# A change to a kernel

A Trainium2 kernel in Tile. Each change is traced through the code before it is run; then its result is given, and at the end why.

## The inputs

From the reference program:

~~~python
D_MODEL = 2048
BATCH = 1
SEQ = 256
DEPTH = 2
D_MIX = D_MODEL
D_SSM = D_MIX // 2
D_ATTN = D_MIX - D_SSM
SSM_GROUP = 16
N_SSM_GROUPS = D_SSM // SSM_GROUP
SSM_STATE = 64
ATTN_HEAD_DIM = 64
ATTN_V_DIM = 2 * ATTN_HEAD_DIM
N_ATTN_HEADS = D_ATTN // ATTN_V_DIM
QK_WIDTH = N_ATTN_HEADS * 2 * ATTN_HEAD_DIM
ROT_DIM = ATTN_HEAD_DIM // 4
ROPE_THETA = 500000.0
Q_BLOCK = 128
DT_MIN = 0.001
DT_MAX = 0.1
LN_EPS = 1e-5
RMS_EPS = 1e-5
DEEPNORM_ALPHA = (2.0 * DEPTH) ** 0.25
DEEPNORM_BETA = (8.0 * DEPTH) ** -0.25
PROJ_SIZES = (D_SSM, D_SSM, QK_WIDTH, QK_WIDTH, D_ATTN, D_ATTN)
D_IN_PROJ = sum(PROJ_SIZES)
PROJ_SPLITS = tuple(int(s) for s in np.cumsum(PROJ_SIZES)[:-1])
kernel_name = "hymba_s5_diffattn_deepnorm_encoder"
~~~

The reference program's inputs, by name, type and shape:

~~~text
x: float32 [1, 256, 2048]
ln_emb_g: float32 [2048]
ln_emb_b: float32 [2048]
w_in: float32 [2, 2048, 6144]
ssm_lam_re: float32 [2, 2, 64, 64]
ssm_lam_im: float32 [2, 2, 64, 64]
ssm_log_step: float32 [2, 2, 64]
ssm_b_re: float32 [2, 2, 64, 64, 16]
ssm_b_im: float32 [2, 2, 64, 64, 16]
ssm_c_re: float32 [2, 2, 64, 16, 64]
ssm_c_im: float32 [2, 2, 64, 16, 64]
ssm_d: float32 [2, 1024]
w_glu: float32 [2, 1024, 1024]
b_glu: float32 [2, 1024]
lambda_q1: float32 [2, 64]
lambda_k1: float32 [2, 64]
lambda_q2: float32 [2, 64]
lambda_k2: float32 [2, 64]
attn_norm_g: float32 [2, 128]
w_out: float32 [2, 2048, 2048]
ln_g: float32 [2, 2048]
ln_b: float32 [2, 2048]
~~~

## The kernel

This version passes the check below.

~~~python
import math
from contextlib import ExitStack
import concourse.bass as bass
import concourse.tile as tile
from concourse import mybir
from concourse._compat import with_exitstack
F32 = mybir.dt.float32
F32R = mybir.dt.float32r
AF = mybir.ActivationFunctionType
ALU = mybir.AluOpType
AX = mybir.AxisListType
D = 2048
S = 256
DEPTH = 2
G = 64
NK = 64
NH = 8
KT = 4
EPS = 1e-5
ALPHA = (2.0 * DEPTH) ** 0.25
TWO_PI = 2.0 * math.pi
MAGIC = 12582912.0
CW1 = 6.28125
CW2 = 1.9350051879882812e-3
CW3 = 3.0199159819567529e-7
C_ID, C_SEL, C_EYE, C_MF, C_MB, C_COS, C_SIN, C_HP, C_W = 0, 128, 192, 208, 209, 210, 466, 722, 723
RAW_BUFS = 4
SPLIT_AHEAD = 2
BUDGET = 1.45
@with_exitstack
def kernel_body(
    ctx: ExitStack,
    tc: tile.TileContext,
    x: bass.AP,
    ln_emb_g: bass.AP,
    ln_emb_b: bass.AP,
    w_in: bass.AP,
    ssm_lam_re: bass.AP,
    ssm_lam_im: bass.AP,
    ssm_log_step: bass.AP,
    ssm_b_re: bass.AP,
    ssm_b_im: bass.AP,
    ssm_c_re: bass.AP,
    ssm_c_im: bass.AP,
    ssm_d: bass.AP,
    w_glu: bass.AP,
    b_glu: bass.AP,
    lambda_q1: bass.AP,
    lambda_k1: bass.AP,
    lambda_q2: bass.AP,
    lambda_k2: bass.AP,
    attn_norm_g: bass.AP,
    w_out: bass.AP,
    ln_g: bass.AP,
    ln_b: bass.AP,
    consts: bass.AP,
    out: bass.AP,
):
    nc = tc.nc
    V, A, PE, GP, SY = nc.vector, nc.scalar, nc.tensor, nc.gpsimd, nc.sync
    mult, add, sub = ALU.mult, ALU.add, ALU.subtract
    sb = ctx.enter_context(tc.tile_pool(name="sb", bufs=1))
    pp = ctx.enter_context(tc.tile_pool(name="pp", bufs=1, space=bass.MemoryType.PSUM))
    def T(shape, tag, bufs=1, dt=F32):
        return sb.tile(shape, dt, tag=tag, name=tag, bufs=bufs)
    def PS(shape, tag, bufs):
        return pp.tile(shape, F32, tag=tag, name=tag, bufs=bufs)
    def tp_bank(shape):
        return PS(shape, "tp", 2)
    def ss_bank(shape):
        return PS(shape, "ss", 2)
    cst = T([128, C_W], "cst")
    SY.dma_start(cst, consts)
    ident = cst[:, C_ID:C_ID + 128]
    sel = cst[:, C_SEL:C_SEL + 64]
    eye = cst[:, C_EYE:C_EYE + 16]
    maskf = cst[:, C_MF:C_MF + 1]
    maskb = cst[:, C_MB:C_MB + 1]
    cos = cst[:, C_COS:C_COS + 256]
    sin = cst[:, C_SIN:C_SIN + 256]
    halfpi = cst[:, C_HP:C_HP + 1]
    mhalf = T([128, 2], "mhalf")
    GP.memset(mhalf, -0.5)
    xv = x[0].rearrange("(k j) d -> j k d", j=4)
    ov = out[0].rearrange("(k j) d -> j k d", j=4)
    xres = tc.dram_tile([S, D], F32, name="xres")
    rpart = tc.dram_tile([S, D], F32, name="rpart")
    u_dr = tc.dram_tile([1024, S], F32, name="u_dr")
    y_dr = tc.dram_tile([1024, S], F32, name="y_dr")
    tab_dr = tc.dram_tile([128, 5, 256], F32, name="tab_dr")
    tabs = {}
    jobs = []
    for l in range(DEPTH):
        for s in range(4):
            jobs += [(l, "in", 0, s), (l, "in", 1, s)]
        order = [2, 3]
        for hp in range(4):
            order += [8 + hp, 12 + hp, 16 + hp]
        order += list(range(20, 24)) + list(range(4, 8))
        for cb in order:
            jobs += [(l, "in", cb, s) for s in range(4)]
        for cb in range(8):
            jobs += [(l, "out", cb, 2), (l, "out", cb, 3)]
        for cb in range(4):
            jobs += [(l, "glu", cb, 0), (l, "glu", cb, 1)]
        for cb in range(8):
            jobs += [(l, "out", cb, 0), (l, "out", cb, 1)]
    raws, split = {}, {}
    def load(i):
        if i >= len(jobs):
            return
        l, kind, cb, s = jobs[i]
        src = {"in": w_in, "glu": w_glu, "out": w_out}[kind][l]
        raw = T([128, KT, 256], "raw", RAW_BUFS)
        SY.dma_start(
            raw,
            src[s * KT * 128:(s + 1) * KT * 128, cb * 256:(cb + 1) * 256].rearrange("(k p) c -> p k c", p=128),
        )
        raws[i] = raw
    def do_split(i):
        if i >= len(jobs):
            return
        raw = raws.pop(i)
        wh = T([128, KT, 256], "wh", SPLIT_AHEAD + 1, F32R)
        wl = T([128, KT, 256], "wl", SPLIT_AHEAD + 1, F32R)
        A.copy(wh, raw)
        V.tensor_tensor(wl, raw, wh.bitcast(F32), sub)
        split[i] = (wh, wl)
    def mm3(o, lh, ll, rh, rl, first, last):
        PE.matmul(o, lhsT=lh, rhs=rh, start=first, stop=False, skip_group_check=True)
        PE.matmul(o, lhsT=lh, rhs=rl, start=False, stop=False, skip_group_check=True)
        PE.matmul(o, lhsT=ll, rhs=rh, start=False, stop=last, skip_group_check=True)
    class Pair:
        def __init__(self):
            self.h = [T([128, 8, 256], f"xh{i}", 1, F32R) for i in range(1)]
            self.l = [T([128, 8, 256], f"xl{i}", 1, F32R) for i in range(1)]
        def more(self):
            self.h.append(T([128, 8, 256], "xh1", 1, F32R))
            self.l.append(T([128, 8, 256], "xl1", 1, F32R))
        def hi(self, kt):
            return self.h[kt // 8][:, kt % 8]
        def lo(self, kt):
            return self.l[kt // 8][:, kt % 8]
    def ln_tiles():
        h = T([128, 16 * 65 * 8], "H")
        r = h[:, 0:4096].rearrange("p (i d) -> p i d", i=2)
        return r, h[:, 4096:6144], h[:, 6144:8192]
    def load_gb(gt, bt, gsrc, bsrc):
        SY.dma_start(gt, gsrc.unsqueeze(0).to_broadcast([128, D]))
        SY.dma_start(bt, bsrc.unsqueeze(0).to_broadcast([128, D]))
    def ln_stats(r, i, c, st):
        V.bn_stats(st[:, i, c, :], r[:, i, c * 512:(c + 1) * 512])
    def ln_finish(r, gt, bt, st, dst):
        ms, rs = [], []
        for i in range(2):
            mv = T([128, 2], "mv", 2)
            V.bn_aggr(mv, st[:, i].rearrange("p c s -> p (c s)"))
            rstd = T([128, 1], "rstd", 2)
            GP.tensor_scalar(rstd, mv[:, 1:2], EPS, None, add)
            GP.tensor_tensor(rstd, rstd, mhalf[:, 0:1], ALU.pow)
            ms.append(mv)
            rs.append(rstd)
        X = None
        if dst is None:
            X = Pair()
            X.more()
        for c in range(4):
            cs = slice(c * 512, (c + 1) * 512)
            for i in range(2):
                V.scalar_tensor_tensor(r[:, i, cs], r[:, i, cs], ms[i][:, 0:1], gt[:, cs], sub, mult)
                V.scalar_tensor_tensor(r[:, i, cs], r[:, i, cs], rs[i], bt[:, cs], mult, add)
            if dst is None:
                SY.dma_start(xres[:, cs].rearrange("(i p) d -> p i d", p=128), r[:, :, cs])
                for k2 in range(2):
                    t = tp_bank([128, 2, 256])
                    for k in range(2):
                        kt = c * 4 + k2 * 2 + k
                        for i in range(2):
                            PE.transpose(t[:, k, i * 128:(i + 1) * 128], r[:, i, kt * 128:(kt + 1) * 128], ident)
                    kt = c * 4 + k2 * 2
                    h, lo_ = X.h[kt // 8][:, kt % 8:kt % 8 + 2], X.l[kt // 8][:, kt % 8:kt % 8 + 2]
                    A.copy(h, t)
                    V.tensor_tensor(lo_, t, h.bitcast(F32), sub)
            else:
                for j in range(4):
                    SY.dma_start(dst[j][:, cs], r[64 * (j % 2):64 * (j % 2) + 64, j // 2, cs])
        return X
    def ssm_tables():
        W = T([128, 14, 128], "a8", 3)
        tab = T([128, 16, 128], "a8", 3)
        lr, li, zr, zi, n, t0, sn, cn, ar, ai, nr, cr, ci, t1 = [W[:, i, :] for i in range(14)]
        ls = T([128, 2], "p_ls")
        for l in range(2):
            ps = slice(64 * l, 64 * l + 64)
            SY.dma_start(lr[ps].rearrange("g (d p) -> g d p", d=2), ssm_lam_re[l].rearrange("d g p -> g d p"))
            SY.dma_start(li[ps].rearrange("g (d p) -> g d p", d=2), ssm_lam_im[l].rearrange("d g p -> g d p"))
            for d in range(2):
                SY.dma_start(ls[ps, d:d + 1], ssm_log_step[l, d].unsqueeze(1))
        step = T([128, 2], "p_st")
        A.activation(step, ls, AF.Exp)
        for d in range(2):
            dsl = slice(64 * d, 64 * d + 64)
            V.tensor_scalar(zr[:, dsl], lr[:, dsl], step[:, d:d + 1], None, mult)
            V.tensor_scalar(zi[:, dsl], li[:, dsl], step[:, d:d + 1], None, mult)
        mag = t1
        A.activation(mag, zr, AF.Exp)
        V.tensor_scalar(n, zi, 1.0 / TWO_PI, MAGIC, mult, add)
        V.tensor_scalar(n, n, MAGIC, None, sub)
        for cw in (CW1, CW2, CW3):
            V.scalar_tensor_tensor(zi, n, -cw, zi, mult, add)
        V.tensor_scalar(zi, zi, 3.1415925, -3.1415925, ALU.min, ALU.max)
        A.activation(sn, zi, AF.Sin)
        A.activation(t0, zi, AF.Abs)
        A.activation(cn, t0, AF.Sin, bias=halfpi, scale=-1.0)
        V.tensor_tensor(ar, mag, cn, mult)
        V.tensor_tensor(ai, mag, sn, mult)
        V.tensor_scalar(nr, ar, 1.0, None, sub)
        den = zr
        V.tensor_tensor(den, lr, lr, mult)
        V.tensor_tensor(t0, li, li, mult)
        V.tensor_tensor(den, den, t0, add)
        V.tensor_tensor(cr, nr, lr, mult)
        V.tensor_tensor(t0, ai, li, mult)
        V.tensor_tensor(cr, cr, t0, add)
        V.tensor_tensor(ci, ai, lr, mult)
        V.tensor_tensor(t0, nr, li, mult)
        V.tensor_tensor(ci, ci, t0, sub)
        V.reciprocal(den, den)
        V.tensor_tensor(tab[:, 0, :], cr, den, mult)
        V.tensor_tensor(tab[:, 4, :], ci, den, mult)
        def cmul(dr, di, pr, pi, qr, qi):
            V.tensor_tensor(dr, pr, qr, mult)
            V.tensor_tensor(t0, pi, qi, mult)
            V.tensor_tensor(dr, dr, t0, sub)
            V.tensor_tensor(di, pr, qi, mult)
            V.tensor_tensor(t0, pi, qr, mult)
            V.tensor_tensor(di, di, t0, add)
        for m in range(1, 4):
            cmul(tab[:, m, :], tab[:, 4 + m, :], tab[:, m - 1, :], tab[:, 3 + m, :], ar, ai)
        V.tensor_copy(tab[:, 8, :], ar)
        V.tensor_copy(tab[:, 12, :], ai)
        for m in range(1, 4):
            cmul(tab[:, 8 + m, :], tab[:, 12 + m, :], tab[:, 7 + m, :], tab[:, 11 + m, :], ar, ai)
        for l in range(2):
            tt = T([128, 5, 256], "tab" if l == 0 else "kx")
            tv = tt[:, 0:4, :].rearrange("p t (g j) -> p t g j", j=4)
            lv = tt[:, 4, :].rearrange("p (v o r g) -> p v o r g", v=2, o=16, r=2)
            ls_ = slice(64 * l, 64 * l + 64)
            for q in range(4):
                t = tp_bank([128, 4, 64])
                for j in range(4):
                    PE.transpose(t[:, j, :], tab[ls_, 4 * q + j, :], ident[ls_, ls_])
                for half in range(2):
                    hs = slice(64 * half, 64 * half + 64)
                    src = t[hs].rearrange("p j g -> p g j")
                    if (half == 0) == (q < 2):
                        src = src[:, :, ::-1]
                    A.copy(tv[hs, q], src)
                if q >= 2:
                    src = t[:, 3, :].rearrange("p (o g) -> p o g", g=4)
                    A.copy(lv[:, q - 2, :, 0, :], src)
                    A.mul(lv[:, q - 2, :, 1, :], src, 1.0 if q == 2 else -1.0)
            if l == 0:
                tabs[0] = tt
            else:
                SY.dma_start(tab_dr, tt)
    cz = [T([128, 2, 8, 32], f"cz{i}") for i in range(2)]
    lt = [T([128, 8, 4, 16], f"lt{i}") for i in range(1)]
    for t in cz + lt:
        GP.memset(t, 0.0)
    class Ssm:
        pass
    ssm = {}
    def ssm_load(l):
        z = ssm[l] = Ssm()
        z.ublocks = 0
        if l == 0:
            z.tab = tabs[0]
        else:
            z.tab = T([128, 5, 256], "tab")
            SY.dma_start(z.tab, tab_dr)
        nat = T([128, 2, 1024], "a8", 3)
        for ri, src in enumerate((ssm_b_re, ssm_b_im)):
            SY.dma_start(nat[64 * ri:64 * ri + 64], src[l].rearrange("d g p c -> g d (p c)"))
        cn = T([128, 2, 8, 128], "a8", 3)
        for ri, src in enumerate((ssm_c_re, ssm_c_im)):
            for d in range(2):
                SY.dma_start(
                    cn[:, ri, :, 64 * d:64 * d + 64],
                    src[l, d].rearrange("(o g) c p -> (g c) o p", o=8),
                )
        z.dd = T([128, 16], "dd")
        GP.memset(z.dd, 0.0)
        for gi in range(4):
            SY.dma_start(
                z.dd[32 * gi:32 * gi + 16, :],
                ssm_d[l].rearrange("(q g c) -> g c q", g=4, c=16)[gi],
            )
        yield 0.0, 2
        z.B = T([128, 2, 64, 16], "bh")
        z.C = T([128, 2, 64, 16], "c8")
        natv = nat.rearrange("q d (p c) -> q (d p) c", c=16)
        Bv = z.B.rearrange("p r g c -> p (r g) c")
        for q in range(4):
            t = tp_bank([128, 4, 128])
            for c in range(4):
                PE.transpose(t[:, c, :], natv[:, :, 4 * q + c], ident)
            A.copy(Bv[:, :, 4 * q:4 * q + 4], t.rearrange("p c g -> p g c"))
            yield 0.0, 1
        Cv = z.C.rearrange("p r (o g) c -> p r o (g c)", o=8)
        for ri in range(2):
            for q in range(2):
                t = tp_bank([128, 4, 128])
                for o in range(4):
                    PE.transpose(t[:, o, :], cn[:, ri, 4 * q + o, :], ident)
                A.mul(Cv[:, ri, 4 * q:4 * q + 4, :], t, 1.0 if ri == 0 else -1.0)
                yield 0.0, 1
    def part(w, z, o, tr, M, m0, m1, op, r):
        gs = slice(8 * o, 8 * o + 8)
        x2 = T([128, 8, 4, 16], "x2")
        for dst, a, m in ((x2, tr + 1, m1), (w[:, r], tr, m0)):
            t = z.tab[:, a, 32 * o:32 * o + 32].rearrange("p (g j) -> p g j", j=4)
            V.tensor_tensor(dst, t.unsqueeze(3).to_broadcast([128, 8, 4, 16]),
                            M[:, m, gs, :].unsqueeze(2).to_broadcast([128, 8, 4, 16]), mult)
        V.tensor_tensor(w[:, r], w[:, r], x2, op)
    def ssm_in(l):
        z = ssm[l]
        z.H = T([128, 16 * 65 * 8], "H").rearrange("p (q k r g) -> p q k r g", q=16, r=2, g=4)
        z.kx = T([128, 16, 7, 16], "kx")
        z.U = T([128, 32, 64], "a8", 3)
        ws = {}
        def wt(o, ri):
            return z.H[:, 2 * o + ri, 0:64].rearrange("p k r g -> p (k r g)").rearrange("p (a b) -> p a b", a=4)
        def trans(o, ri):
            t = tp_bank([128, 4, 128])
            for pr in range(4):
                PE.transpose(t[:, pr, :], ws[o][:, ri, 2 * pr:2 * pr + 2].rearrange("p g j c -> p (g j c)"), ident)
            A.copy(wt(o, ri), t)
        def kernels(o):
            w, c_ = ws[o], cz[o % 2]
            k_ps = tp_bank([128, 2, 64])
            for g in range(8):
                for ri in range(2):
                    gi = g % 4
                    PE.matmul(k_ps[32 * gi:32 * gi + 32, g // 4, :], lhsT=c_[:, ri, g, :],
                              rhs=w[:, ri, g].rearrange("p j c -> p (j c)"),
                              start=ri == 0, stop=ri == 1, tile_position=(0, 32 * gi))
            kx = z.kx[:, 2 * o:2 * o + 2].rearrange("p q m c -> p q (m c)")
            A.activation(kx[:, :, 0:64], k_ps, AF.Copy, scale=maskf)
            A.activation(kx[:, :, 64:112], k_ps[:, :, 16:64], AF.Copy, scale=maskb)
            V.scalar_tensor_tensor(kx[:, :, 48:64], k_ps[:, :, 0:16], maskb, kx[:, :, 48:64], mult, add)
        def states(o):
            ps = []
            for g2 in range(2):
                rows = slice(64 * g2, 64 * g2 + 64)
                s_ = ss_bank([128, 2, 4, 64])
                ps.append(s_)
                for ri in range(2):
                    w = wt(o, ri)
                    for pr in range(4):
                        u = z.U[rows, 4 * o + pr, :]
                        for d in range(2):
                            ds = slice(64 * d, 64 * d + 64)
                            PE.matmul(s_[ds, ri, pr, :], lhsT=w[rows, pr, ds],
                                      rhs=u if d == 0 else u[:, ::-1], start=True, stop=True)
            for g2 in range(2):
                for q in range(2):
                    A.copy(z.H[:, 2 * o + q, 1:65, :, g2::2].rearrange("p k r g -> p r g k"),
                           ps[g2][:, :, 2 * q:2 * q + 2, :])
        done = 0
        for o in range(10):
            if o < 8:
                w = ws[o] = T([128, 2, 8, 4, 16], "w4", 2)
                part(w, z, o, 0, z.B, 0, 1, sub, 0)
                gs = slice(8 * o, 8 * o + 8)
                GP.tensor_copy(cz[o % 2][0:64, :, :, 0:16], z.C[0:64, :, gs, :])
                GP.tensor_copy(cz[o % 2][64:128, :, :, 16:32], z.C[64:128, :, gs, :])
            if 0 < o <= 8:
                trans(o - 1, 1)
                kernels(o - 1)
            yield 1.8, 1
            if o < 8:
                part(ws[o], z, o, 0, z.B, 1, 0, add, 1)
                trans(o, 0)
            while done < o and done < 2 * z.ublocks:
                states(done)
                done += 1
                yield 1.8 if done == 1 else 0.3, 1
            if o == 8:
                kd = z.kx[:, :, 3, :]
                t = T([128, 16, 16], "x2")
                V.tensor_tensor(t, eye.unsqueeze(1).to_broadcast([128, 16, 16]),
                                z.dd.unsqueeze(2).to_broadcast([128, 16, 16]), mult)
                V.tensor_tensor(kd, kd, t, add)
            yield 1.8, 1
        while done < 8:
            if done < 2 * z.ublocks:
                states(done)
                done += 1
            yield 0.1, 1
        GP.memset(z.H[:, :, 0], 0.0)
    def ssm_scan(l):
        z = ssm[l]
        lam = z.tab[:, 4, :].rearrange("p (v q e) -> p v q e", v=2, q=16)
        for s in range(1, 64):
            h = z.H[:, :, s].rearrange("p q r g -> p q (r g)")
            nx = z.H[:, :, s + 1]
            a = T([128, 2, 16, 2, 4], "sa", 2)
            V.tensor_tensor(a.rearrange("p v q r g -> p v q (r g)"), lam,
                            h.unsqueeze(1).to_broadcast([128, 2, 16, 8]), mult)
            V.tensor_tensor(a[:, 0], a[:, 0], nx, add)
            V.tensor_tensor(nx, a[:, 0], a[:, 1, :, ::-1, :], add)
            yield 0.72, 0
    def ssm_out(l):
        z = ssm[l]
        y4s = {}
        hcs = T([128, 2, 2, 2, 4, 64], "bh")
        z.yT = z.yh = None
        selv = sel.rearrange("p (a b c) -> p a b c", a=2, b=2)
        ws = {}
        lps = {}
        def toep(o):
            lp = tp_bank([128, 2, 4, 2, 16])
            for q in range(2):
                kx = z.kx[:, 2 * o + q].rearrange("p m c -> p (m c)")
                for j in range(4):
                    for g2 in range(2):
                        PE.matmul(lp[64 * g2:64 * g2 + 64, q, j], lhsT=kx[:, 16 * (3 - j):16 * (3 - j) + 64],
                                  rhs=selv[:, :, g2, :], start=True, stop=True)
            for q in range(2):
                for g2 in range(2):
                    rows = slice(64 * g2, 64 * g2 + 64)
                    A.copy(lt[0][rows, 4 * q + g2:4 * q + 4:2], lp[rows, q].rearrange("p j g c -> p g j c"))
        def outputs(o):
            yp = ss_bank([128, 4, 64])
            w, hc = ws[o], hcs[:, o % 2]
            for g in range(8):
                dst = yp[64 * (g % 2):64 * (g % 2) + 64, g // 2, :]
                for ri in range(2):
                    PE.matmul(dst, lhsT=w[:, ri, g].rearrange("p j c -> p (j c)"),
                              rhs=hc[:, g // 4, ri, g % 4, :], start=ri == 0, stop=False)
                PE.matmul(dst, lhsT=lt[0][:, g].rearrange("p j c -> p (j c)"),
                          rhs=z.U[:, 4 * o + g // 2, :], start=False, stop=True)
            if o % 2 == 0:
                y4s[o // 2] = T([128, 8, 64], "ub", 2)
            A.copy(y4s[o // 2][:, 4 * (o % 2):4 * (o % 2) + 4, :], yp)
        yv = y_dr.rearrange("(q g c) (j k) -> g j c q k", g=2, c=16, j=4)
        def ready(n):
            for g2 in range(2):
                for j in range(4):
                    SY.dma_start(yv[g2, j][:, 8 * n:8 * n + 8], y4s[n][64 * g2 + 16 * j:64 * g2 + 16 * j + 16])
        def load_y():
            z.yT = T([128, 8, 256], "a8", 3)
            for n in range(2):
                SY.dma_start(z.yT[:, 4 * n:4 * n + 4],
                             y_dr[512 * n:512 * n + 512].rearrange("(o p) t -> p o t", p=128))
        def split_y():
            z.yh = T([128, 8, 256], "bh", 1, F32R)
            z.yl = T([128, 8, 256], "c8", 1, F32R)
            for c in range(4):
                cs = slice(2 * c, 2 * c + 2)
                A.activation(z.yT[:, cs], z.yT[:, cs], AF.Gelu_apprx_tanh)
            for c in range(4):
                cs = slice(2 * c, 2 * c + 2)
                A.copy(z.yh[:, cs], z.yT[:, cs])
                V.tensor_tensor(z.yl[:, cs], z.yT[:, cs], z.yh[:, cs].bitcast(F32), sub)
        for o in range(9):
            if o < 8:
                w = ws[o] = T([128, 2, 8, 4, 16], "w4", 2)
                part(w, z, o, 2, z.C, 0, 1, add, 0)
                for q in range(2):
                    hc = hcs[:, o % 2, q]
                    src = z.H[:, 2 * o + q, 0:64]
                    A.copy(hc[0:64], src[0:64].rearrange("p k r g -> p r g k"))
                    A.copy(hc[64:128], src[64:128, ::-1].rearrange("p k r g -> p r g k"))
            if o > 0:
                outputs(o - 1)
                if o % 2 == 0:
                    ready(o // 2 - 1)
            yield 1.8, 1
            if o < 8:
                part(ws[o], z, o, 2, z.C, 1, 0, sub, 1)
                toep(o)
                yield 1.8, 1
        load_y()
        yield 0.0, 2
        split_y()
        yield 2.0, 0
    swap = list(range(8, 16)) + list(range(0, 8)) + list(range(16, 32))
    def lam_of(l):
        t = T([128, 4, 64], "lv", 1)
        for i, src in enumerate((lambda_q1, lambda_k1, lambda_q2, lambda_k2)):
            SY.dma_start(t[:, i, :], src[l:l + 1, :].to_broadcast([128, 64]))
        tv = t.rearrange("p (m k) d -> p m k d", m=2)
        V.tensor_tensor(tv[:, :, 0, :], tv[:, :, 0, :], tv[:, :, 1, :], mult)
        s2 = T([128, 2], "ls2", 2)
        V.tensor_reduce(s2, tv[:, :, 0, :], AX.X, add)
        e2 = T([128, 2], "le2", 2)
        A.activation(e2, s2, AF.Exp)
        neg = T([128, 1], "nlam", 2)
        init = 0.8 - 0.6 * math.exp(-0.3 * l)
        V.scalar_tensor_tensor(neg, e2[:, 1:2], -init, e2[:, 0:1], add, sub)
        gs = T([128, 1], "gsc", 2)
        SY.dma_start(gs, attn_norm_g[l].unsqueeze(1))
        V.tensor_scalar(gs, gs, 1.0 - init, None, mult)
        return neg, gs
    def rotary(ps, tag, scale, store):
        qs = T([128, 2, 256], "qs")
        A.activation(qs, ps, AF.Copy, scale=scale)
        yield 0.0, 1
        sh = T([128, 2, 256], "sh")
        qr = store[tag] = T([128, 2, 256], tag)
        cb = cos.unsqueeze(1).to_broadcast([128, 2, 256])
        sb_ = sin.unsqueeze(1).to_broadcast([128, 2, 256])
        V.stream_shuffle(sh, qs, swap)
        V.tensor_tensor(qr, qs, cb, mult)
        yield 1.2, 1
        V.tensor_tensor(sh, sh, sb_, mult)
        V.tensor_tensor(qr, qr, sh, add)
        yield 1.2, 0
    def head(hp, h, store, v, oT, neg, gsc):
        if h:
            yield 0.0, 3
        qr, kr = store["qr"], store["kr"]
        sc = PS([128, 2, 2, 256], "sc", 1)
        for m in range(2):
            rows = slice(64 * m, 64 * m + 64)
            for i in range(2):
                PE.matmul(sc[:, m, i, :], lhsT=qr[rows, h, i * 128:(i + 1) * 128], rhs=kr[rows, h, :],
                          start=True, stop=True)
        yield 0.0, 1
        mx = T([128, 4], "mx", 2)
        V.tensor_reduce(mx, sc.rearrange("p m i k -> p (m i) k"), AX.X, ALU.max, negate=True)
        e = T([128, 2, 2, 256], "e4")
        sm = T([128, 4], "sm", 2)
        for m in range(2):
            for i in range(2):
                c = 2 * m + i
                A.activation(e[:, m, i, :], sc[:, m, i, :], AF.Exp, bias=mx[:, c:c + 1], accum_out=sm[:, c:c + 1])
        yield 1.2, 1
        rc = T([128, 4], "rc", 2)
        V.reciprocal(rc, sm)
        V.scalar_tensor_tensor(rc[:, 2:4], sm[:, 0:2], neg, rc[:, 2:4], mult, mult)
        for i in range(2):
            V.scalar_tensor_tensor(e[:, 0, i, :], e[:, 1, i, :], rc[:, 2 + i:3 + i], e[:, 0, i, :], mult, add)
        yield 0.9, 1
        tw = tp_bank([128, 2, 256])
        for i in range(2):
            for k in range(2):
                PE.transpose(tw[:, k, i * 128:(i + 1) * 128], e[:, 0, i, k * 128:(k + 1) * 128], ident)
        wT = T([128, 2, 256], "wT")
        A.copy(wT, tw)
        yield 0.0, 1
        o = ss_bank([128, 2, 128])
        for i in range(2):
            for k in range(2):
                PE.matmul(o[:, i, :], lhsT=wT[:, k, i * 128:(i + 1) * 128], rhs=v[:, k, h * 128:(h + 1) * 128],
                          start=k == 0, stop=k == 1)
        ms = T([128, 2], "ms", 2)
        sq = T([128, 2, 128], "sq")
        for i in range(2):
            A.activation(sq[:, i, :], o[:, i, :], AF.Square, scale=rc[:, i:i + 1], accum_out=ms[:, i:i + 1])
        GP.tensor_scalar(ms, ms, 1.0 / 128.0, EPS, mult, add)
        GP.tensor_tensor(ms, ms, mhalf, ALU.pow)
        GP.tensor_tensor(ms, ms, rc[:, 0:2], mult)
        on = T([128, 2, 128], "on")
        for i in range(2):
            A.activation(on[:, i, :], o[:, i, :], AF.Copy, scale=ms[:, i:i + 1])
        yield 0.0, 1
        t = tp_bank([128, 256])
        for i in range(2):
            PE.transpose(t[:, i * 128:(i + 1) * 128], on[:, i, :], ident)
        A.activation(oT[:, 2 * hp + h, :], t, AF.Copy, scale=gsc)
        yield 0.0, 0
    lanes = []
    clock = [0, 0.0]
    class Lane:
        def __init__(self, gen, prio, after=None):
            self.gen, self.prio, self.at, self.done, self.after = gen, prio, 0, False, after
            lanes.append(self)
            lanes.sort(key=lambda a: a.prio)
        def one(self):
            try:
                cost, gap = next(self.gen)
            except StopIteration:
                self.done = True
                lanes.remove(self)
                return 0.0
            self.at = clock[0] + gap
            return cost
        def ready(self):
            return self.at <= clock[0] and (self.after is None or self.after.done)
    def side(budget):
        clock[0] += 1
        clock[1] = min(clock[1] + budget, budget)
        moved = True
        while moved and clock[1] > 0:
            moved = False
            for a in list(lanes):
                if clock[1] > 0 and a.ready() and not a.done:
                    clock[1] -= a.one()
                    moved = True
                    break
    def finish(lane):
        while not lane.done:
            if lane.after is not None:
                finish(lane.after)
            lane.one()
    r, gt, bt = ln_tiles()
    for j in range(4):
        SY.dma_start(r[64 * (j % 2):64 * (j % 2) + 64, j // 2, :], xv[j])
    load_gb(gt, bt, ln_emb_g, ln_emb_b)
    for i in range(RAW_BUFS):
        load(i)
    st = T([128, 2, 4, 6], "st")
    for i in range(2):
        for c in range(4):
            ln_stats(r, i, c, st)
    for i in range(SPLIT_AHEAD):
        do_split(i)
        load(RAW_BUFS + i)
    X = ln_finish(r, gt, bt, st, None)
    ssm_tables()
    ji = 0
    def step(fn, budget=BUDGET):
        nonlocal ji
        do_split(ji + SPLIT_AHEAD)
        load(ji + SPLIT_AHEAD + RAW_BUFS)
        wh, wl = split.pop(ji)
        fn(wh, wl)
        ji += 1
        side(budget)
    def acc_bank():
        return PS([128, 2, 256], "acc", 2)
    def sub_step(acc, s, hi, lo, k0, k1, tok_major=False, budget=BUDGET):
        def fn(wh, wl):
            for m in range(2):
                ms = slice(m * 128, (m + 1) * 128)
                for k in range(KT):
                    kt = s * KT + k
                    first, last = m == 0 and kt == k0, kt == k1
                    if tok_major:
                        mm3(acc[:, m, :], hi(kt)[:, ms], lo(kt)[:, ms], wh[:, k, :], wl[:, k, :], first, last)
                    else:
                        mm3(acc[:, m, :], wh[:, k, ms], wl[:, k, ms], hi(kt), lo(kt), first, last)
        step(fn, budget)
    def block(hi, lo, n=4, tok_major=False):
        acc = acc_bank()
        for s in range(n):
            sub_step(acc, s, hi, lo, 0, n * KT - 1, tok_major)
        return acc
    l_load = Lane(ssm_load(0), 1)
    for l in range(DEPTH):
        finish(l_load)
        z = ssm[l]
        l_in = Lane(ssm_in(l), 3)
        uview = u_dr.rearrange("(q g c) (j k) -> g j c q k", g=2, c=16, j=4)
        l_in.one()
        def u_done(b, acc):
            ub = T([128, 2, 256], "ub", 2)
            A.copy(ub, acc)
            SY.dma_start(u_dr[256 * b:256 * b + 256].rearrange("(o p) t -> p o t", p=128), ub)
            for g2 in range(2):
                for j in range(4):
                    SY.dma_start(z.U[64 * g2 + 16 * j:64 * g2 + 16 * j + 16, 8 * b:8 * b + 8],
                                 uview[g2, j][:, 8 * b:8 * b + 8])
            z.ublocks = b + 1
        hi, lo = X.hi, X.lo
        acc2 = [acc_bank(), acc_bank()]
        for s in range(4):
            for b in range(2):
                sub_step(acc2[b], s, hi, lo, 0, 15)
                if s == 3:
                    u_done(b, acc2[b])
        for b in (2, 3):
            u_done(b, block(hi, lo))
        neg, gsc = lam_of(l)
        l_scan = Lane(ssm_scan(l), 5, after=l_in)
        oT = T([128, 8, 256], "a8", 3)
        store = {}
        heads = []
        for hp in range(4):
            acc = block(hi, lo)
            for a in heads:
                finish(a)
            rq = Lane(rotary(acc, "qr", 0.125, store), 0)
            rq.one()
            acc = block(hi, lo)
            finish(rq)
            rk = Lane(rotary(acc, "kr", 1.0, store), 0)
            rk.one()
            acc = block(hi, lo, tok_major=True)
            v = T([128, 2, 256], "v", 2)
            A.copy(v, acc)
            finish(rk)
            if hp == 0:
                l_out = Lane(ssm_out(l), 4, after=l_scan)
            heads = [Lane(head(hp, h, store, v, oT, neg, gsc), 1 + 0.1 * h) for h in range(2)]
        for b in range(4):
            acc = block(hi, lo)
            if b == 3:
                for a in heads:
                    finish(a)
            sg = T([128, 2, 256], "qs" if b == 3 else "sh")
            A.activation(sg, acc, AF.Silu)
            V.tensor_tensor(oT[:, 2 * b:2 * b + 2, :], oT[:, 2 * b:2 * b + 2, :], sg, mult)
        sgs = T([128, 8, 256], "a8", 3)
        for b in range(4):
            acc = block(hi, lo)
            A.activation(sgs[:, 2 * b:2 * b + 2, :], acc, AF.Silu)
        M = Pair()
        for c in range(4):
            cs = slice(2 * c, 2 * c + 2)
            A.copy(M.h[0][:, cs], oT[:, cs])
            V.tensor_tensor(M.l[0][:, cs], oT[:, cs], M.h[0][:, cs].bitcast(F32), sub)
        for cb in range(8):
            cs = slice(cb * 256, (cb + 1) * 256)
            xr = T([128, 2, 256], "xr", 2)
            SY.dma_start(xr, xres[:, cs].rearrange("(i p) d -> p i d", p=128))
            acc = acc_bank()
            for s in (0, 1):
                sub_step(acc, s, M.hi, M.lo, 0, 7, tok_major=True)
            V.scalar_tensor_tensor(xr, xr, ALPHA, acc, mult, add)
            SY.dma_start(rpart[:, cs].rearrange("(i p) d -> p i d", p=128), xr)
        finish(l_out)
        V.tensor_tensor(sgs, sgs, z.yT, mult)
        bg = T([128, 8], "bg", 2)
        SY.dma_start(bg, b_glu[l].rearrange("(o p) -> p o", p=128))
        M.more()
        for b in range(4):
            acc = block(lambda k: z.yh[:, k], lambda k: z.yl[:, k], 2)
            for m in range(2):
                o = 2 * b + m
                sg = T([128, 256], "sq")
                A.activation(sg, acc[:, m, :], AF.Sigmoid, bias=bg[:, o:o + 1])
                V.tensor_tensor(sg, sg, sgs[:, o, :], mult)
                A.copy(M.h[1][:, o, :], sg)
                V.tensor_tensor(M.l[1][:, o, :], sg, M.h[1][:, o, :].bitcast(F32), sub)
        r, gt, bt = ln_tiles()
        load_gb(gt, bt, ln_g[l], ln_b[l])
        st = T([128, 2, 4, 6], "st")
        if l + 1 < DEPTH:
            l_load = Lane(ssm_load(l + 1), 1)
        for cb in range(8):
            cs = slice(cb * 256, (cb + 1) * 256)
            xr = T([128, 2, 256], "xr", 2)
            SY.dma_start(xr, rpart[:, cs].rearrange("(i p) d -> p i d", p=128))
            acc = acc_bank()
            for s in (2, 3):
                sub_step(acc, s, M.hi, M.lo, 8, 15, tok_major=True)
            V.tensor_tensor(r[:, :, cs], xr, acc, add)
            if cb % 2:
                for i in range(2):
                    ln_stats(r, i, cb // 2, st)
        X = ln_finish(r, gt, bt, st, None if l + 1 < DEPTH else ov)
def _constants():
    import numpy as np
    f32 = np.float32
    c = np.zeros((128, C_W), f32)
    c[:, C_ID:C_ID + 128] = np.eye(128)
    for g in range(4):
        for d in range(2):
            for i in range(16):
                p = 32 * g + 16 * d + i
                c[p, C_SEL + 16 * g + i] = 1
                if d == 0:
                    c[p, C_EYE + i] = 1
                    c[p, C_MF] = 1
                else:
                    c[p, C_MB] = 1
    inv = f32(500000.0) ** (-np.arange(0, 16, 2, dtype=f32) / f32(16))
    t = np.arange(256)
    pos = (4 * (t % 64) + t // 64).astype(f32)
    ang = (inv.astype(f32)[:, None] * pos[None, :]).astype(f32)
    c[:, C_COS:C_COS + 256] = 1
    for m in range(2):
        c[64 * m:64 * m + 8, C_COS:C_COS + 256] = np.cos(ang)
        c[64 * m + 8:64 * m + 16, C_COS:C_COS + 256] = np.cos(ang)
        c[64 * m:64 * m + 8, C_SIN:C_SIN + 256] = -np.sin(ang)
        c[64 * m + 8:64 * m + 16, C_SIN:C_SIN + 256] = np.sin(ang)
    c[:, C_HP] = math.pi / 2
    return c
_INS = ['x', 'ln_emb_g', 'ln_emb_b', 'w_in', 'ssm_lam_re', 'ssm_lam_im', 'ssm_log_step',
        'ssm_b_re', 'ssm_b_im', 'ssm_c_re', 'ssm_c_im', 'ssm_d', 'w_glu', 'b_glu',
        'lambda_q1', 'lambda_k1', 'lambda_q2', 'lambda_k2', 'attn_norm_g', 'w_out', 'ln_g', 'ln_b']
_OUTS = [((1, S, D), 'float32')]
def kernel(**inputs):
    import numpy as _np
    import concourse.bacc as _bacc
    import concourse.tile as _tile
    from concourse import mybir as _mybir
    from concourse.bass_utils import run_bass_kernel_spmd as _run
    nc = _bacc.Bacc("TRN2", target_bir_lowering=False, num_devices=1)
    arrays, args = {}, []
    for name in _INS + ['consts']:
        a = _constants() if name == 'consts' else _np.ascontiguousarray(inputs[name])
        arrays[f"in_{name}_dram"] = a
        args.append(nc.dram_tensor(f"in_{name}_dram", a.shape, _mybir.dt.from_np(a.dtype), kind="ExternalInput").ap())
    for i, (shape, dtype) in enumerate(_OUTS):
        dt = _mybir.dt.from_np(_np.dtype(dtype))
        args.append(nc.dram_tensor(f"out_{i}_dram", shape, dt, kind="ExternalOutput").ap())
    with _tile.TileContext(nc) as tc:
        kernel_body(tc, *args)
    r = _run(nc, [arrays], core_ids=[0])
    got = tuple(r.results[0][f"out_{i}_dram"] for i in range(len(_OUTS)))
    return got[0]
~~~

## The check

Each version is built for the chip and then run in the instruction-level simulator with its race detector on. The run must end, and the outputs must be finite and agree with the reference within bounds. A version can fail by a data race, a semaphore race, a deadlock, NaN or inf, wrong values, a read of memory that it has not written, or a refusal by the build. The simulator fills memory that was never written with NaN and refuses most reads of bytes that still belong to an earlier tile. Tile gives a tile its slot at its first write; tiles of one tag take their slots in the order in which the code first writes them, while other ready work may be reordered; a deadlock over slots is found when the kernel is built.

## Change 1, to the kernel above

~~~diff
--- before.py
+++ after.py
@@ -150,7 +150,7 @@
         SY.dma_start(bt, bsrc.unsqueeze(0).to_broadcast([128, D]))
     def ln_stats(r, i, c, st):
         V.bn_stats(st[:, i, c, :], r[:, i, c * 512:(c + 1) * 512])
-    def ln_finish(r, gt, bt, st, dst):
+    def ln_finish(r, gt, bt, st, dst, box):
         ms, rs = [], []
         for i in range(2):
             mv = T([128, 2], "mv", 2)
@@ -162,7 +162,7 @@
             rs.append(rstd)
         X = None
         if dst is None:
-            X = Pair()
+            X = box[0] = Pair()
             X.more()
         for c in range(4):
             cs = slice(c * 512, (c + 1) * 512)
@@ -181,10 +181,10 @@
                     h, lo_ = X.h[kt // 8][:, kt % 8:kt % 8 + 2], X.l[kt // 8][:, kt % 8:kt % 8 + 2]
                     A.copy(h, t)
                     V.tensor_tensor(lo_, t, h.bitcast(F32), sub)
+                yield c
             else:
                 for j in range(4):
                     SY.dma_start(dst[j][:, cs], r[64 * (j % 2):64 * (j % 2) + 64, j // 2, cs])
-        return X
     def ssm_tables():
         W = T([128, 14, 128], "a8", 3)
         tab = T([128, 16, 128], "a8", 3)
@@ -204,6 +204,7 @@
             V.tensor_scalar(zi[:, dsl], li[:, dsl], step[:, d:d + 1], None, mult)
         mag = t1
         A.activation(mag, zr, AF.Exp)
+        yield 1.0, 1
         V.tensor_scalar(n, zi, 1.0 / TWO_PI, MAGIC, mult, add)
         V.tensor_scalar(n, n, MAGIC, None, sub)
         for cw in (CW1, CW2, CW3):
@@ -212,6 +213,7 @@
         A.activation(sn, zi, AF.Sin)
         A.activation(t0, zi, AF.Abs)
         A.activation(cn, t0, AF.Sin, bias=halfpi, scale=-1.0)
+        yield 1.0, 1
         V.tensor_tensor(ar, mag, cn, mult)
         V.tensor_tensor(ai, mag, sn, mult)
         V.tensor_scalar(nr, ar, 1.0, None, sub)
@@ -225,6 +227,7 @@
         V.tensor_tensor(ci, ai, lr, mult)
         V.tensor_tensor(t0, nr, li, mult)
         V.tensor_tensor(ci, ci, t0, sub)
+        yield 2.0, 1
         V.reciprocal(den, den)
         V.tensor_tensor(tab[:, 0, :], cr, den, mult)
         V.tensor_tensor(tab[:, 4, :], ci, den, mult)
@@ -237,10 +240,12 @@
             V.tensor_tensor(di, di, t0, add)
         for m in range(1, 4):
             cmul(tab[:, m, :], tab[:, 4 + m, :], tab[:, m - 1, :], tab[:, 3 + m, :], ar, ai)
+            yield 1.2, 1
         V.tensor_copy(tab[:, 8, :], ar)
         V.tensor_copy(tab[:, 12, :], ai)
         for m in range(1, 4):
             cmul(tab[:, 8 + m, :], tab[:, 12 + m, :], tab[:, 7 + m, :], tab[:, 11 + m, :], ar, ai)
+            yield 1.2, 1
         for l in range(2):
             tt = T([128, 5, 256], "tab" if l == 0 else "kx")
             tv = tt[:, 0:4, :].rearrange("p t (g j) -> p t g j", j=4)
@@ -260,6 +265,7 @@
                     src = t[:, 3, :].rearrange("p (o g) -> p o g", g=4)
                     A.copy(lv[:, q - 2, :, 0, :], src)
                     A.mul(lv[:, q - 2, :, 1, :], src, 1.0 if q == 2 else -1.0)
+                yield 0.0, 1
             if l == 0:
                 tabs[0] = tt
             else:
@@ -274,11 +280,9 @@
     def ssm_load(l):
         z = ssm[l] = Ssm()
         z.ublocks = 0
-        if l == 0:
-            z.tab = tabs[0]
-        else:
-            z.tab = T([128, 5, 256], "tab")
-            SY.dma_start(z.tab, tab_dr)
+        if l:
+            tabs[l] = T([128, 5, 256], "tab")
+            SY.dma_start(tabs[l], tab_dr)
         nat = T([128, 2, 1024], "a8", 3)
         for ri, src in enumerate((ssm_b_re, ssm_b_im)):
             SY.dma_start(nat[64 * ri:64 * ri + 64], src[l].rearrange("d g p c -> g d (p c)"))
@@ -325,9 +329,9 @@
         V.tensor_tensor(w[:, r], w[:, r], x2, op)
     def ssm_in(l):
         z = ssm[l]
+        z.tab = tabs[l]
         z.H = T([128, 16 * 65 * 8], "H").rearrange("p (q k r g) -> p q k r g", q=16, r=2, g=4)
         z.kx = T([128, 16, 7, 16], "kx")
-        z.U = T([128, 32, 64], "a8", 3)
         ws = {}
         def wt(o, ri):
             return z.H[:, 2 * o + ri, 0:64].rearrange("p k r g -> p (k r g)").rearrange("p (a b) -> p a b", a=4)
@@ -589,15 +593,18 @@
             self.at = clock[0] + gap
             return cost
         def ready(self):
-            return self.at <= clock[0] and (self.after is None or self.after.done)
+            return not self.done and self.at <= clock[0] and (self.after is None or self.after.done)
     def side(budget):
         clock[0] += 1
         clock[1] = min(clock[1] + budget, budget)
+        for a in list(lanes):
+            if a.prio < 2 and a.ready():
+                clock[1] -= a.one()
         moved = True
         while moved and clock[1] > 0:
             moved = False
             for a in list(lanes):
-                if clock[1] > 0 and a.ready() and not a.done:
+                if a.prio >= 2 and a.ready():
                     clock[1] -= a.one()
                     moved = True
                     break
@@ -619,8 +626,8 @@
     for i in range(SPLIT_AHEAD):
         do_split(i)
         load(RAW_BUFS + i)
-    X = ln_finish(r, gt, bt, st, None)
-    ssm_tables()
+    box = {}
+    ln = ln_finish(r, gt, bt, st, None, box)
     ji = 0
     def step(fn, budget=BUDGET):
         nonlocal ji
@@ -649,13 +656,19 @@
         for s in range(n):
             sub_step(acc, s, hi, lo, 0, n * KT - 1, tok_major)
         return acc
-    l_load = Lane(ssm_load(0), 1)
     for l in range(DEPTH):
-        finish(l_load)
+        next(ln)
+        X = box[0]
+        if l == 0:
+            l_load = Lane(ssm_load(0), 1)
+            l_load.one()
+            l_tab = Lane(ssm_tables(), 1)
+        else:
+            finish(l_load)
         z = ssm[l]
-        l_in = Lane(ssm_in(l), 3)
+        z.U = T([128, 32, 64], "a8", 3)
+        l_in = Lane(ssm_in(l), 3, after=l_tab)
         uview = u_dr.rearrange("(q g c) (j k) -> g j c q k", g=2, c=16, j=4)
-        l_in.one()
         def u_done(b, acc):
             ub = T([128, 2, 256], "ub", 2)
             A.copy(ub, acc)
@@ -672,6 +685,7 @@
                 sub_step(acc2[b], s, hi, lo, 0, 15)
                 if s == 3:
                     u_done(b, acc2[b])
+            next(ln, None)
         for b in (2, 3):
             u_done(b, block(hi, lo))
         neg, gsc = lam_of(l)
@@ -752,7 +766,9 @@
             if cb % 2:
                 for i in range(2):
                     ln_stats(r, i, cb // 2, st)
-        X = ln_finish(r, gt, bt, st, None if l + 1 < DEPTH else ov)
+        ln = ln_finish(r, gt, bt, st, None if l + 1 < DEPTH else ov, box)
+    for _ in ln:
+        pass
 def _constants():
     import numpy as np
     f32 = np.float32
~~~

### Trace

1. The diff, hunk by hunk.
- `ln_finish` becomes a generator. It publishes `X` in `box[0]` and yields after each 512-column chunk. It touches tag "H" (`r`, `gt`, `bt`), `xh*`/`xl*` and PSUM tag "tp".
- `ssm_tables` becomes a generator with several yields. It touches `W` and `tab` in "a8", plus "tab", "kx" and "tp".
- `ssm_load` stores `tabs[l]`, and `ssm_in` now sets `z.tab = tabs[l]`.
- `z.U` ("a8", 3 slots) moves from `ssm_in` to the layer loop.
- `ready` also tests `done`. `side` runs every ready lane with prio below 2 once, then spends the budget on the others.
- In the layer loop, `next(ln)` runs first, `l_in` gets `after=l_tab`, `l_in.one()` is gone, and `next(ln, None)` follows each `s`.
- At the end, `for _ in ln: pass` drains the last LayerNorm.

2. Chunk order against the matmuls. The first `next(ln)` runs c=0, which writes kt 0..3. `sub_step` with s=0 reads kt 0..3. `next(ln, None)` after s=0 runs c=1 (kt 4..7), after s=1 runs c=2, and after s=2 runs c=3. The call after s=3 exhausts the generator. Each `X` slice is therefore written before its read. For the last layer `dst` is `ov`, the yield is never reached, and the final `for` loop runs the whole body. `box[0]` is set before the first yield, so `X = box[0]` is bound.

3. Names: does `z.tab` exist when it is read? `part` and `ssm_scan` are its readers. `ssm_in(0)` begins only after `l_tab` is done, and `ssm_tables` sets `tabs[0]` by then. For l=1, the line that sets `tabs[1]` has run by the time `finish(l_load)` returns. The table in `tab_dr` is stored by `ssm_tables` before that lane ends, ahead of the load in code. This closes.

4. "a8" in layer 0. First writes come in the code order nat, cn (`l_load.one()`), W (clock 1), tab, U.
- `l_load` has gap 2, so B quarters q=0..3 run at clocks 2..5.
- `l_tab` writes `tab[:, 0, :]` at clock 4, while nat is last read at clock 5. That write waits for nat's slot. The q=3 transposes do not depend on `tab`, so ready work can go ahead and free it.
- `U` is first written after the seventh step (clock 7), while cn is read until clock 9. Those transposes need only cn and "tp", and nothing in their path needs `U`. The table transposes start at clock 10, after them.
No cycle follows here, since later ready work may be reordered.

5. "H" in layer 0. `r`, `gt` and `bt` are views of one "H" tile, and `T` defaults to `bufs=1`. `z.H` is a second "H" tile. Its first write is `A.copy(wt(o, ri), t)` in `trans`. Layer 0's `l_in` waits for `l_tab`, whose nine arithmetic sections take clocks 1..9, with transposes from clock 10 on. The `ln` chunks end by clock 8. So the old "H" is last read before the new one is written, in code order.

6. "H" in layer 1: does the same hold? Finishing `l_out` of layer 0 finished `l_scan`, `l_in` and, through `after`, `l_tab`. So `self.after.done` is already true for the new `l_in`, and nothing ties it to `ln`. Only `next(ln)` c=0 has run. Chunks c=1..3 still have to read `r`.

7. Budget at that point. No lane with prio 2 or more ran during the last output blocks, and `ssm_load` yields cost 0.0. So `clock[1]` stands at 1.45 when layer 1 starts.
- Step s=0, b=0: budget 1.45. `l_in` runs o=0 up to its first yield: `w4`, `part`, `cz`. Cost 1.8 leaves -0.35.
- Step s=0, b=1: budget 1.10. `l_in` runs `part(..., 1, 0, add, 1)` and `trans(0, 0)`, whose copy writes `wt(0, 0)`, the first write of the new "H". Cost 1.8 leaves -0.70.
- `next(ln)` runs c=1.
- Step s=1, b=0: budget 0.75, still above 0. `l_in` runs o=1: `trans(0, 1)` and then `kernels(0)`. Left: -1.05.
- Step s=1, b=1: budget 0.40, so `l_in` runs again with `trans(1, 0)`.
- Only then does `next(ln)` run c=2.

8. PSUM tag "tp" has 2 slots. The bank of `trans(0, 0)` is filled by PE transposes of `ws[0]`, which need no "H". It is released only after `A.copy(wt(o, ri), t)`. That copy needs the single "H" slot, so it waits for the old "H" tile to be released, meaning after the last read of `r` in c=3.

9. Chunk c=1 has two "tp" tiles. With one bank stuck, both can pass in turn through the other bank. Their copies go to `X.h` and `X.l`, which are free of "H". So one stuck bank alone would not stop the kernel.

10. `trans(0, 1)` then takes the second bank. Its copy also writes `z.H`, so it is stuck on the same slot. The next "tp" tile in code is `k_ps` of `kernels(0)`, followed by `trans(1, 0)`. The "tp" tiles of c=2 come after these. Tiles of one tag are first written in code order, so c=2 cannot overtake.

11. Can reordering of other ready work open this? The release of the old "H" needs the transposes `PE.transpose(t[:, k, ...], r[:, i, ...], ident)` of c=2 and c=3. They need a "tp" bank. Both banks wait for copies into the new "H", and the new "H" waits for the old one. Every edge is a slot, the code order of a tag's first writes, or a real data read, and no engine order is involved. The cycle is closed on any schedule. A second "H" buffer does not exist, since the tag's `bufs` is 1 at both calls.

12. Remaining places. `M`'s pairs are last read in the output blocks before `next(ln)` of layer 1, so "xh0" and "xl0" are free. `st` is read in `bn_aggr` during the first `next(ln)`. "kx" is written by the table generator before `ssm_in(0)` creates its own tile. The `U` move needs no new operand form. None of these fails first.

13. Weighing. The layer-1 cycle is certain: old "H" needs "tp", both "tp" banks need new "H", and new "H" needs old "H". It arises from slot assignment, so it should be met while the kernel is built, before any value or race can appear. The forecast is a deadlock over slots.

Verdict before the run: it deadlocks (chance of passing: 4 in 100).

### Result

The version deadlocked.

~~~text
DeadlockException: Deadlock detected!
Tile w4_6956 (needed by I-6959, InstTensorTensor from kernel.py::327) is waiting for a slot of tag 'w4' (without tag= or offset=, a tile's tag is its name) of pool 'sb' (bufs=2); all of that tag's slots are held by w4_6738, w4_6834.
Tile x2_7068 (needed by I-7069, InstTensorTensor from kernel.py::327) is waiting for a slot of tag 'x2' (without tag= or offset=, a tile's tag is its name) of pool 'sb' (bufs=1); all of that tag's slots are held by x2_6957.
Tile H_6736 (needed by I-6784, InstTensorCopy from kernel.py::342) is waiting for a slot of tag 'H' (without tag= or offset=, a tile's tag is its name) of pool 'sb' (bufs=1); all of that tag's slots are held by H_6080.
Tile xr_11695 (needed by I-11696, InstDMACopy from kernel.py::733) is waiting for a slot of tag 'xr' (without tag= or offset=, a tile's tag is its name) of pool 'sb' (bufs=2); all of that tag's slots are held by xr_11436, xr_11569.
Tile tp_6847 (needed by I-6848, InstMatmult from kernel.py::349) is waiting for a slot of tag 'tp' (without tag= or offset=, a tile's tag is its name) of pool 'pp' (bufs=2); all of that tag's slots are held by tp_6779, tp_6841.
Tile wh_6989 (needed by I-6991, InstTensorCopy from kernel.py::126) is waiting for a slot of tag 'wh' (without tag= or offset=, a tile's tag is its name) of pool 'sb' (bufs=3); all of that tag's slots are held by wh_6804, wh_6867, wh_6926.
Tile raw_6993 (needed by I-6994, InstDMACopy from kernel.py::115) is waiting for a slot of tag 'raw' (without tag= or offset=, a tile's tag is its name) of pool 'sb' (bufs=4); all of that tag's slots are held by raw_6749, raw_6808, raw_6871, raw_6930.
If the tiles on a line above must be live at the same time, raise bufs= for their tag or give some of them another tag.
  line 818, in kernel: with _tile.TileContext(nc) as tc:
~~~

## Trying a fix

Steps 7 to 11 found it: `H_6736` (copy, line 342) waits on `H_6080`, while `tp_6779` and `tp_6841` block `k_ps`, `tp_6847`. `l_in` must not be startable in layer 1 before `ln` is exhausted; its creation therefore moves below the `s` loop.

~~~diff
--- before.py
+++ after.py
@@ -668,5 +668,4 @@
         z = ssm[l]
         z.U = T([128, 32, 64], "a8", 3)
-        l_in = Lane(ssm_in(l), 3, after=l_tab)
         uview = u_dr.rearrange("(q g c) (j k) -> g j c q k", g=2, c=16, j=4)
         def u_done(b, acc):
@@ -687,4 +686,5 @@
                     u_done(b, acc2[b])
             next(ln, None)
+        l_in = Lane(ssm_in(l), 3, after=l_tab)
         for b in (2, 3):
             u_done(b, block(hi, lo))
~~~

All four chunks now stand before `trans(0, 0)` in code, so every "tp" tile that reads the old "H" precedes those that need the new one. Layer 0 starts `ssm_in` at clock 18 as before. No tile is added, and `z.U` stays where `u_done` needs it. Layer 1 starts its lane eight steps later, which shifts its tiles against the heads; a slot cycle hidden there is the remaining risk, judged small. Chance of passing: 86 in 100.

The patched version passed the check.

The passing run confirms the placement in the simulator; the patched version was not run on a chip. The patch cures the fault and keeps both generators, but layer 1's `ssm_in` now stands in code after the chunks and the first eight steps. "must not be startable in layer 1 before `ln` is exhausted" is too strong: c=3 runs after s=2, and the call after s=3 only ends the generator.

## Why change 1 failed

The rule that decides the case comes from the stated behaviour of Tile: tiles of one tag are first written in the order of the code. So once copies that wait for an old tile's slot hold every bank of a shared tag, a later reader of the old tile that needs a bank of that tag can get none, and the old tile is never released. Before the change `X = ln_finish(...)` ran whole before `ssm_in`, which protected these lines in both layers.

On a chip. The build stops while the instructions are being ordered, so no program exists and nothing reaches a chip.

The trace in hindsight. Steps 6 to 11 decided it and hold. Step 6 saw that `l_tab` is already done in layer 1, and step 7's budgets (1.45, 1.10, 0.75, 0.40) fix the code order. The printed ids agree: the 19 ids from 6785 to 6803 fit chunk c=1, between the copy I-6784 and `wh_6804`. Steps 4 and 5, on "a8" and on "H" in layer 0, are borne out by the patched version, which passed with those parts of the change in place.

To carry over. When a phase is split into a generator and interleaved with another, list the single-slot tags that both use, and check that the gate of the second still waits for the first in every layer. Then walk the shared PSUM tag in code order, to see whether copies that need the new tile can hold every bank that the old tile's last readers need.
